# Final norm's sum of squares: the first six columns accumulated on GpSimd instead of TensorE, with the semaphore hand-offs between ScalarE, GpSimd and TensorE

A Trainium2 kernel in raw Bass, reviewed for correctness before it was run.

## The reference

~~~python
import jax, jax.numpy as jnp
from jax import lax
import numpy as np
import math
D_MODEL = 1024
BATCH = 1
SEQ = 512
DEPTH = 1
CHUNK = 64
MIX_WIDTH = D_MODEL
CONV_W = MIX_WIDTH // 2
LRU_W = MIX_WIDTH - CONV_W
N_CONV_HEADS = 8
N_LRU_HEADS = 8
CONV_HD = CONV_W // N_CONV_HEADS
LRU_HD = LRU_W // N_LRU_HEADS
SHORT_CONV_K = 3
LRU_CONV_K = 4
LRU_C = 8.0
N_IN = 3 * CONV_W + 2 * LRU_W
PEER_HEADS = 8
PEER_TOPK = 16
N_KEYS = 128
N_EXPERTS = N_KEYS * N_KEYS
PEER_DK = 128
PEER_DK_HALF = PEER_DK // 2
PEER_BLOCK = 128
EPS = 1e-6
def rmsnorm(x, g):
    x32 = x.astype(jnp.float32)
    y = x32 * lax.rsqrt(jnp.mean(x32 * x32, axis=-1, keepdims=True) + EPS)
    return y.astype(x.dtype) * g
def head_rmsnorm(y, g, n_heads):
    b, s, w = y.shape
    yh = y.reshape(b, s, n_heads, w // n_heads).astype(jnp.float32)
    yh = yh * lax.rsqrt(jnp.mean(yh * yh, axis=-1, keepdims=True) + EPS)
    return yh.reshape(b, s, w).astype(y.dtype) * g
def modulate(h, shift, scale):
    return h * (1.0 + scale[:, None, :]) + shift[:, None, :]
def causal_dwconv(x, w):
    k_w = w.shape[0]
    s = x.shape[1]
    xp = jnp.pad(x, ((0, 0), (k_w - 1, 0), (0, 0)))
    out = xp[:, 0:s] * w[0]
    for k in range(1, k_w):
        out = out + xp[:, k:k + s] * w[k]
    return out
def rg_lru(xr, w_r, b_r, w_i, b_i, lam):
    b, s, _ = xr.shape
    xh = xr.reshape(b, s, N_LRU_HEADS, LRU_HD)
    r = jax.nn.sigmoid(jnp.einsum('bshi,hij->bshj', xh, w_r) + b_r).astype(jnp.float32)
    i = jax.nn.sigmoid(jnp.einsum('bshi,hij->bshj', xh, w_i) + b_i).astype(jnp.float32)
    log_a = -LRU_C * r * jax.nn.softplus(-lam.astype(jnp.float32))
    a = jnp.exp(log_a)
    u = jnp.sqrt(-jnp.expm1(2.0 * log_a)) * (i * xh.astype(jnp.float32))
    def combine(e1, e2):
        a1, b1 = e1
        a2, b2 = e2
        return a1 * a2, a2 * b1 + b2
    _, h = lax.associative_scan(combine, (a, u), axis=1)
    return h.reshape(b, s, LRU_W).astype(xr.dtype)
def peer(h, w_q, sub_keys, expert_u, expert_v):
    b, s, d = h.shape
    t = b * s
    hb = h.reshape(t // PEER_BLOCK, PEER_BLOCK, d)
    kk = PEER_TOPK * PEER_TOPK
    def block(xb):
        p = xb.shape[0]
        q = (xb @ w_q).reshape(p, PEER_HEADS, 2, PEER_DK_HALF)
        sc = jnp.einsum('phcd,hcnd->phcn', q, sub_keys).astype(jnp.float32)
        top_s, top_i = lax.top_k(sc, PEER_TOPK)
        cand_s = (top_s[:, :, 0, :, None] + top_s[:, :, 1, None, :]).reshape(p, PEER_HEADS, kk)
        cand_i = (top_i[:, :, 0, :, None] * N_KEYS + top_i[:, :, 1, None, :]).reshape(p, PEER_HEADS, kk)
        best_s, best_pos = lax.top_k(cand_s, PEER_TOPK)
        idx = jnp.take_along_axis(cand_i, best_pos, axis=-1)
        g = jax.nn.softmax(best_s, axis=-1)
        u_sel = expert_u[idx]
        act = jax.nn.gelu(jnp.einsum('phkd,pd->phk', u_sel, xb), approximate=False)
        coef = (g * act.astype(jnp.float32)).astype(xb.dtype)
        return jnp.einsum('phk,phkd->pd', coef, expert_v[idx])
    return lax.map(block, hb).reshape(b, s, d)
def first_inputs(seed: int = 0) -> dict:
    key = jax.random.key(seed)
    ks = jax.random.split(key, 24)
    f32 = jnp.float32
    L = DEPTH
    def nrm(k, shape, scale):
        return jax.random.normal(k, shape, f32) * scale
    a8 = jax.random.uniform(ks[13], (L, N_LRU_HEADS, LRU_HD), f32, 0.9, 0.999)
    a_base = a8 ** (1.0 / LRU_C)
    lru_lambda = jnp.log(a_base) - jnp.log1p(-a_base)
    return {
        "x": nrm(ks[0], (BATCH, SEQ, D_MODEL), 1.0),
        "c": nrm(ks[1], (BATCH, D_MODEL), 1.0),
        "w_ada": nrm(ks[2], (L, D_MODEL, 6 * D_MODEL), 0.5 * D_MODEL ** -0.5),
        "b_ada": nrm(ks[3], (L, 6 * D_MODEL), 0.02),
        "norm1_g": 1.0 + nrm(ks[4], (L, D_MODEL), 0.02),
        "w_in": nrm(ks[5], (L, D_MODEL, N_IN), D_MODEL ** -0.5),
        "conv_a_w": nrm(ks[6], (L, SHORT_CONV_K, CONV_W), SHORT_CONV_K ** -0.5),
        "conv_b_w": nrm(ks[7], (L, LRU_CONV_K, LRU_W), LRU_CONV_K ** -0.5),
        "conv_b_b": nrm(ks[8], (L, LRU_W), 0.02),
        "w_r": nrm(ks[9], (L, N_LRU_HEADS, LRU_HD, LRU_HD), LRU_HD ** -0.5),
        "b_r": nrm(ks[10], (L, N_LRU_HEADS, LRU_HD), 0.02),
        "w_i": nrm(ks[11], (L, N_LRU_HEADS, LRU_HD, LRU_HD), LRU_HD ** -0.5),
        "b_i": nrm(ks[12], (L, N_LRU_HEADS, LRU_HD), 0.02),
        "lru_lambda": lru_lambda,
        "gn_a": 1.0 + nrm(ks[14], (L, CONV_W), 0.02),
        "gn_b": 1.0 + nrm(ks[15], (L, LRU_W), 0.02),
        "w_out": nrm(ks[16], (L, MIX_WIDTH, D_MODEL), MIX_WIDTH ** -0.5),
        "norm2_g": 1.0 + nrm(ks[17], (L, D_MODEL), 0.02),
        "w_q": nrm(ks[18], (L, D_MODEL, PEER_HEADS * PEER_DK), D_MODEL ** -0.5),
        "sub_keys": nrm(ks[19], (L, PEER_HEADS, 2, N_KEYS, PEER_DK_HALF), PEER_DK_HALF ** -0.5),
        "expert_u": nrm(ks[20], (L, N_EXPERTS, D_MODEL), D_MODEL ** -0.5),
        "expert_v": nrm(ks[21], (L, N_EXPERTS, D_MODEL), PEER_HEADS ** -0.5),
        "final_g": 1.0 + nrm(ks[22], (D_MODEL,), 0.02),
    }
def first_block(x, c, w_ada, b_ada, norm1_g, w_in, conv_a_w, conv_b_w, conv_b_b,
              w_r, b_r, w_i, b_i, lru_lambda, gn_a, gn_b, w_out,
              norm2_g, w_q, sub_keys, expert_u, expert_v, final_g):
    c_act = jax.nn.silu(c)
    for l in range(DEPTH):
        ada = c_act @ w_ada[l] + b_ada[l]
        sh1, sc1, g1, sh2, sc2, g2 = jnp.split(ada, 6, axis=-1)
        h = modulate(rmsnorm(x, norm1_g[l]), sh1, sc1)
        z = h @ w_in[l]
        gate_b, gate_c, xa, xr, gr = jnp.split(
            z, [CONV_W, 2 * CONV_W, 3 * CONV_W, 3 * CONV_W + LRU_W], axis=-1)
        y_a = gate_b * causal_dwconv(gate_c * xa, conv_a_w[l])
        xr = causal_dwconv(xr, conv_b_w[l]) + conv_b_b[l]
        y_b = rg_lru(xr, w_r[l], b_r[l], w_i[l], b_i[l], lru_lambda[l]) * jax.nn.gelu(gr)
        y = jnp.concatenate([head_rmsnorm(y_a, gn_a[l], N_CONV_HEADS),
                             head_rmsnorm(y_b, gn_b[l], N_LRU_HEADS)], axis=-1) @ w_out[l]
        x = x + g1[:, None, :] * y
        h = modulate(rmsnorm(x, norm2_g[l]), sh2, sc2)
        x = x + g2[:, None, :] * peer(h, w_q[l], sub_keys[l], expert_u[l], expert_v[l])
    return rmsnorm(x, final_g)
MIX_WIDTH_2 = D_MODEL
MOBA_WIDTH = MIX_WIDTH_2 // 2
MOBA_HEAD_DIM = 64
MOBA_HEADS = MOBA_WIDTH // MOBA_HEAD_DIM
MOBA_BLOCK = 256
MOBA_TOPK = 3
QUERY_CHUNK = 128
GDN_WIDTH = MIX_WIDTH_2 - MOBA_WIDTH
GDN_HEAD_DIM = 128
GDN_HEADS = GDN_WIDTH // GDN_HEAD_DIM
GDN_CONV = 4
GDN_CHUNK = 64
IN_SPLITS = (MOBA_WIDTH,) * 4 + (GDN_WIDTH,) * 4 + (GDN_HEADS, GDN_HEADS)
IN_WIDTH = sum(IN_SPLITS)
RMS_EPS = 1e-6
NEG_INF = -1e30
def rms_norm(x, w):
    xf = x.astype(jnp.float32)
    y = xf * lax.rsqrt(jnp.mean(xf * xf, axis=-1, keepdims=True) + RMS_EPS)
    return (y * w.astype(jnp.float32)).astype(x.dtype)
def alibi_slopes(n_heads):
    start = 2.0 ** (-8.0 / n_heads)
    return jnp.asarray(start ** np.arange(1, n_heads + 1), dtype=jnp.float32)
def moba_attention(q, k, v):
    B, T, H, dh = q.shape
    nb = -(-T // MOBA_BLOCK)
    pad = nb * MOBA_BLOCK - T
    n_qc = T // QUERY_CHUNK
    k_sel = min(MOBA_TOPK, nb - 1)
    scale = dh ** -0.5
    slopes = alibi_slopes(H)
    qh = q.transpose(0, 2, 1, 3)
    pad_cfg = ((0, 0), (0, pad), (0, 0), (0, 0))
    kb = jnp.pad(k, pad_cfg).reshape(B, nb, MOBA_BLOCK, H, dh).transpose(0, 3, 1, 2, 4)
    vb = jnp.pad(v, pad_cfg).reshape(B, nb, MOBA_BLOCK, H, dh).transpose(0, 3, 1, 2, 4)
    kbar = jnp.mean(kb.astype(jnp.float32), axis=3)
    blk_off = jnp.arange(MOBA_BLOCK)
    head_idx = jnp.arange(H)[:, None, None]
    def chunk_attend(step):
        bi = step // n_qc
        q0 = (step % n_qc) * QUERY_CHUNK
        own = q0 // MOBA_BLOCK
        qc = lax.dynamic_slice_in_dim(qh[bi], q0, QUERY_CHUNK, axis=1)
        kb_b, vb_b = kb[bi], vb[bi]
        t_pos = q0 + jnp.arange(QUERY_CHUNK)
        k_own = lax.dynamic_index_in_dim(kb_b, own, axis=1, keepdims=False)
        v_own = lax.dynamic_index_in_dim(vb_b, own, axis=1, keepdims=False)
        dist_own = (t_pos[:, None] - (own * MOBA_BLOCK + blk_off)[None, :]).astype(jnp.float32)
        logit_own = (jnp.einsum('hqd,hkd->hqk', qc, k_own).astype(jnp.float32) * scale
                     - slopes[:, None, None] * dist_own)
        logit_own = jnp.where(dist_own >= 0, logit_own, NEG_INF)
        if k_sel == 0:
            p = jax.nn.softmax(logit_own, axis=-1).astype(v.dtype)
            return jnp.einsum('hqk,hkd->hqd', p, v_own)
        gate = jnp.einsum('hqd,hnd->hqn', qc.astype(jnp.float32), kbar[bi])
        gate = jnp.where(jnp.arange(nb) < own, gate, NEG_INF)
        _, sel = lax.top_k(gate, k_sel)
        k_g = kb_b[head_idx, sel]
        v_g = vb_b[head_idx, sel]
        s_sel = sel[..., None] * MOBA_BLOCK + blk_off
        dist_sel = (t_pos[None, :, None, None] - s_sel).astype(jnp.float32)
        logit_sel = (jnp.einsum('hqd,hqnkd->hqnk', qc, k_g).astype(jnp.float32) * scale
                     - slopes[:, None, None, None] * dist_sel)
        valid = (jnp.arange(k_sel) < own)[None, None, :, None]
        logit_sel = jnp.where(valid, logit_sel, NEG_INF).reshape(H, QUERY_CHUNK, k_sel * MOBA_BLOCK)
        p = jax.nn.softmax(jnp.concatenate([logit_sel, logit_own], axis=-1), axis=-1).astype(v.dtype)
        p_sel = p[..., :k_sel * MOBA_BLOCK].reshape(H, QUERY_CHUNK, k_sel, MOBA_BLOCK)
        p_own = p[..., k_sel * MOBA_BLOCK:]
        return (jnp.einsum('hqnk,hqnkd->hqd', p_sel, v_g)
                + jnp.einsum('hqk,hkd->hqd', p_own, v_own))
    out = lax.map(chunk_attend, jnp.arange(B * n_qc))
    out = out.reshape(B, n_qc, H, QUERY_CHUNK, dh).transpose(0, 1, 3, 2, 4)
    return out.reshape(B, T, H * dh)
def causal_depthwise_conv(x, w):
    K, C = w.shape
    return lax.conv_general_dilated(
        x, w[:, None, :].astype(x.dtype), window_strides=(1,), padding=((K - 1, 0),),
        dimension_numbers=('NWC', 'WIO', 'NWC'), feature_group_count=C)
def l2_normalize(x):
    return x * lax.rsqrt(jnp.sum(x * x, axis=-1, keepdims=True) + RMS_EPS)
def gated_delta_rule(q, k, v, g, beta):
    B, T, H, dk = q.shape
    dv = v.shape[-1]
    C = GDN_CHUNK
    nc = T // C
    q = l2_normalize(q) * (dk ** -0.5)
    k = l2_normalize(k)
    def chunks(t):
        return t.reshape(B, nc, C, H, -1).transpose(1, 0, 3, 2, 4)
    q, k, v = chunks(q), chunks(k), chunks(v)
    beta = beta.reshape(B, nc, C, H).transpose(1, 0, 3, 2)
    gc = jnp.cumsum(g.reshape(B, nc, C, H).transpose(1, 0, 3, 2), axis=-1)
    causal = jnp.tril(jnp.ones((C, C), dtype=bool))
    strict = jnp.tril(jnp.ones((C, C), dtype=bool), -1)
    decay = jnp.exp(jnp.where(causal, gc[..., :, None] - gc[..., None, :], -jnp.inf))
    k_beta = k * beta[..., None]
    a = jnp.where(strict, jnp.einsum('nbhid,nbhjd->nbhij', k_beta, k) * decay, 0.0)
    eye = jnp.eye(C, dtype=jnp.float32)
    t_inv = lax.linalg.triangular_solve(a + eye, jnp.broadcast_to(eye, a.shape),
                                        left_side=True, lower=True, unit_diagonal=True)
    u = t_inv @ (v * beta[..., None])
    w = t_inv @ (k_beta * jnp.exp(gc)[..., None])
    intra = jnp.where(causal, jnp.einsum('nbhid,nbhjd->nbhij', q, k) * decay, 0.0)
    q_dec = q * jnp.exp(gc)[..., None]
    k_dec = k * jnp.exp(gc[..., -1:] - gc)[..., None]
    g_last = jnp.exp(gc[..., -1])
    def step(S, xs):
        q_i, k_i, u_i, w_i, intra_i, gl = xs
        v_new = u_i - w_i @ S
        o = q_i @ S + intra_i @ v_new
        S = S * gl[..., None, None] + jnp.einsum('bhcd,bhce->bhde', k_i, v_new)
        return S, o
    S0 = jnp.zeros((B, H, dk, dv), dtype=jnp.float32)
    _, o = lax.scan(step, S0, (q_dec, k_dec, u, w, intra, g_last))
    return o.transpose(1, 0, 3, 2, 4).reshape(B, T, H, dv)
def hybrid_layer(x, norm_pre_w, w_in, conv_w, a_log, dt_bias, gdn_norm_w, w_out, norm_post_w):
    B, T, _ = x.shape
    h = rms_norm(x, norm_pre_w)
    proj = h @ w_in.astype(x.dtype)
    split_at = list(np.cumsum(IN_SPLITS)[:-1])
    a_q, a_k, a_v, a_z, d_q, d_k, d_v, d_z, d_b, d_a = jnp.split(proj, split_at, axis=-1)
    heads_a = lambda t: t.reshape(B, T, MOBA_HEADS, MOBA_HEAD_DIM)
    moba_out = moba_attention(heads_a(a_q), heads_a(a_k), heads_a(a_v)) * jax.nn.silu(a_z)
    qkv = jax.nn.silu(causal_depthwise_conv(jnp.concatenate([d_q, d_k, d_v], axis=-1), conv_w))
    g_q, g_k, g_v = jnp.split(qkv, 3, axis=-1)
    heads_b = lambda t: t.reshape(B, T, GDN_HEADS, GDN_HEAD_DIM).astype(jnp.float32)
    beta = jax.nn.sigmoid(d_b.astype(jnp.float32))
    g = -jnp.exp(a_log.astype(jnp.float32)) * jax.nn.softplus(
        d_a.astype(jnp.float32) + dt_bias.astype(jnp.float32))
    o = gated_delta_rule(heads_b(g_q), heads_b(g_k), heads_b(g_v), g, beta)
    gdn_out = rms_norm(o, gdn_norm_w).reshape(B, T, GDN_WIDTH).astype(x.dtype) * jax.nn.silu(d_z)
    mixed = jnp.concatenate([moba_out, gdn_out], axis=-1) @ w_out.astype(x.dtype)
    return x + rms_norm(mixed, norm_post_w)
def second_inputs(seed: int = 0) -> dict:
    key = jax.random.key(seed)
    ks = jax.random.split(key, 9)
    f32 = jnp.float32
    x = jax.random.normal(ks[0], (BATCH, SEQ, D_MODEL), f32)
    norm_pre_w = 1.0 + 0.05 * jax.random.normal(ks[1], (DEPTH, D_MODEL), f32)
    w_in = jax.random.normal(ks[2], (DEPTH, D_MODEL, IN_WIDTH), f32) * D_MODEL ** -0.5
    conv_w = jax.random.normal(ks[3], (DEPTH, GDN_CONV, 3 * GDN_WIDTH), f32) * GDN_CONV ** -0.5
    a_log = jnp.log(jax.random.uniform(ks[4], (DEPTH, GDN_HEADS), f32, minval=1.0, maxval=16.0))
    dt = jnp.exp(jax.random.uniform(ks[5], (DEPTH, GDN_HEADS), f32,
                                    minval=math.log(1e-3), maxval=math.log(1e-1)))
    dt_bias = dt + jnp.log(-jnp.expm1(-dt))
    gdn_norm_w = 1.0 + 0.05 * jax.random.normal(ks[6], (DEPTH, GDN_HEAD_DIM), f32)
    w_out = jax.random.normal(ks[7], (DEPTH, MIX_WIDTH_2, D_MODEL), f32) * MIX_WIDTH_2 ** -0.5
    norm_post_w = 1.0 + 0.05 * jax.random.normal(ks[8], (DEPTH, D_MODEL), f32)
    return {"x": x, "norm_pre_w": norm_pre_w, "w_in": w_in, "conv_w": conv_w,
            "a_log": a_log, "dt_bias": dt_bias, "gdn_norm_w": gdn_norm_w,
            "w_out": w_out, "norm_post_w": norm_post_w}
def second_block(x, norm_pre_w, w_in, conv_w, a_log, dt_bias, gdn_norm_w, w_out, norm_post_w):
    for layer in range(DEPTH):
        x = hybrid_layer(x, norm_pre_w[layer], w_in[layer], conv_w[layer], a_log[layer],
                         dt_bias[layer], gdn_norm_w[layer], w_out[layer], norm_post_w[layer])
    return x
def setup_inputs(seed=0):
    out = dict(first_inputs(seed))
    for name, value in second_inputs(seed + 1).items():
        if name != "x":
            out[name + "_2"] = value
    return out
def reference(
    x, c, w_ada, b_ada, norm1_g, w_in, conv_a_w, conv_b_w, conv_b_b, w_r, b_r, w_i, b_i,
    lru_lambda, gn_a, gn_b, w_out, norm2_g, w_q, sub_keys, expert_u, expert_v, final_g,
    norm_pre_w_2, w_in_2, conv_w_2, a_log_2, dt_bias_2, gdn_norm_w_2, w_out_2, norm_post_w_2,
):
    x = first_block(
        x, c, w_ada, b_ada, norm1_g, w_in, conv_a_w, conv_b_w, conv_b_b, w_r, b_r, w_i, b_i,
        lru_lambda, gn_a, gn_b, w_out, norm2_g, w_q, sub_keys, expert_u, expert_v, final_g,
    )
    return second_block(
        x, norm_pre_w_2, w_in_2, conv_w_2, a_log_2, dt_bias_2, gdn_norm_w_2, w_out_2,
        norm_post_w_2,
    )
_drawn_inputs = setup_inputs
def setup_inputs(seed=0):
    import zlib
    import numpy as np
    out = dict(_drawn_inputs(seed))
    spreads = {}
    factors = {'norm1_g': 3.989, 'b_r': 8.0, 'b_i': 8.0, 'gn_a': 7.615, 'gn_b': 7.588, 'norm2_g': 5.241}
    for name, (base, spread) in spreads.items():
        noise = np.random.default_rng([zlib.crc32(name.encode()), seed]).standard_normal(out[name].shape)
        drawn = base * np.exp(spread * noise) if base else spread * noise
        out[name] = __import__('jax').numpy.asarray(drawn.astype(out[name].dtype))
    for name, factor in factors.items():
        out[name] = (out[name] * factor).astype(out[name].dtype)
    return out
~~~

## The kernel before

This version passed the check below.

Parts that the change does not touch are left out, as marked.

~~~python
from contextlib import ExitStack
import concourse.bass as bass
from concourse import mybir
P = 128
D = 1024
KC = D // P
T = 512
TB = T // P
F32 = mybir.dt.float32
F32R = mybir.dt.float32r
U32 = mybir.dt.uint32
ALU = mybir.AluOpType
ACT = mybir.ActivationFunctionType
AX_X = mybir.AxisListType.X
EPS = 1e-6
HEADS = 8
TOPK = 16
N_KEYS = 128
LOWEST = -3.0e38
RAW = 4
SPLIT = 2
U_IN = 0
U_OUT = U_IN + 20
U_Q = U_OUT + 8
U_EU = U_Q + 8
U_EV = U_EU + N_KEYS
U_IN2 = U_EV + N_KEYS
U_OUT2 = U_IN2 + 32
U_END = U_OUT2 + 8
QUAD = 4
WT = 32
GROUP = 4
ONEHOT = 16
TOK_PER_UNIT = 8
TD = 384
GT = TD // P
TB_ORDER = (3, 0, 1, 2)
SLOTS = 128
BANDS = ((0, 2, 16, 0), (2, 2, 8, 32), (4, 4, 4, 48), (8, 8, 2, 64))
SUMS = 80
RING_U = 8
RING = 11
COLS = {}
# ... lines 44 to 49 left out
N_COLS = _n
GH = 4
LEVELS = 7
MH = 8
# ... lines 54 to 139 left out
JOBS, READERS = {}, []
# ... lines 141 to 193 left out
def build(nc, A, out):
    with ExitStack() as ctx:
        def sb(name, shape, dt=F32):
            return ctx.enter_context(nc.sbuf_tensor(name, shape, dt))
        def sem(name):
            return ctx.enter_context(nc.semaphore(name))
        PS = ctx.enter_context(nc.psum_tensor("PS", [P, 8, 512], F32))
# ... lines 201 to 213 left out
        ARENA = 31136
# ... lines 215 to 266 left out
        S = region("S", 0, TB * HEADS * 2, N_KEYS)
# ... lines 268 to 285 left out
        topv = region("topv", 18688, 16, TOPK)
        topi = region("topi", 18944, 16, TOPK, dt=U32)
        bestv = region("bestv", 23312, TB * HEADS, TOPK)
        bestp = region("bestp", 19584, HEADS, TOPK, dt=U32)
        pickf = region("pickf", 19968, 2, 128)
        zs = region("zs", 23824, 2, TB * HEADS)
        routed_sb = [region(f"routed{i}", 20240 + 384 * i, 3, 128) for i in range(TB)]
        routeT = region("routeT", 21776, 3, TD)
        row_f = region("row_f", 22928, 1, 128)[:, 0, :]
        row_i = region("row_i", 23056, 1, 128, dt=U32)[:, 0, :]
        dots = region("dots", 23888, 1, SLOTS)[:, 0, :]
        dgel = region("dgel", 24016, 1, SLOTS)[:, 0, :]
        gate_q = region("gate_q", 0, 2, QUAD * TD)
        gel_q = region("gel_q", 3072, 2, QUAD * TD)
        craw = region("craw", 8192, 2, TD)
        cv = region("cv", 0, 12, T)
        th2 = region("th2", 6144, 2, T)
        AT = region("AT", 6144, TB, 512)
        IT = region("IT", 8192, TB, 512)
        Dm = region("Dm", 10240, TB, 512)
        Dq = region("Dq", 10240, TB, 512)
        DTm = region("DTm", 12288, TB, 512)
        M1 = region("M1", 14336, 2, 512)
        AO = region("AO", 15360, 2, 512)
        KBd = region("KBd", 16384, 1, 512)[:, 0, :]
        KB = raw[:, 0, :].rearrange("p (a b) -> p a b", a=2)
        VB = raw[:, 1, :].rearrange("p (a b) -> p a b", a=2)
        avt = raw[:, 2:4, :].rearrange("p a (b c) -> p (a b) c", b=2)
        aq = region("aq", 18432, 4, T)
        ak = region("ak", 20480, 4, T)
        av = region("av", 22528, 4, T)
        masks = region("masks", 28184, LEVELS, P)
        ND = region("ND", 29080, 1, 512)[:, 0, :]
        state = region("state", 29592, 1, 512)[:, 0, :]
        cin = region("cin", 30104, 2, 516)
        az = region("az", 24600, 4, T)
        dz012 = region("dz012", 16896, 3, T)
        dz = [dz012[:, 0, :], dz012[:, 1, :], dz012[:, 2, :], region("dz3", 30104, 1, T)[:, 0, :]]
        L = region("L", 22528, 3, 512)
        PT = [region("PT0", 24064, 1, 512)[:, 0, :], region("PT1", 30616, 1, 512)[:, 0, :]]
        rr = region("rr", 29592, 1, 512)[:, 0, :]
        xsq = rr
        gres = region("gres", 12288, GH, T)
        otok = cv[:, 8:12, :]
        gscratch = region("gscratch", 10240, 4, P)
        mx = region("mx", 0, KC, T)
        end_sq = region("end_sq", 6144, 2, T)
        small2 = sb("small2", [P, 496])
        ba_hi = sb("ba_hi", [P, KC, 8], F32R)
        ba_lo = sb("ba_lo", [P, KC, 8], F32R)
        def cols2(at, n):
            return small2[:, at:at + n]
        ba = cols2(0, 32)
        beta, dx, dax, dexp, dz_, dt1, dt2, dacc, rate = (cols2(32 + 16 * i, 16) for i in range(9))
        gcum = cols2(176, 48)
        egcum = cols2(224, 48)
        ngc = cols2(272, 16)
        bge = cols2(288, 16)
        ealog = cols2(304, 4)
        hgdn = cols2(308, 1)
        nmax = cols2(320, 32)
        gsum = cols2(464, 16)
        grms = cols2(480, 16)
        psum_ = cols2(352, 32)
        prec = cols2(384, 32)
        hc2w = cols2(416, 48)
        def h4(ap):
            return ap.rearrange("p (h n) -> p h n", h=GH)
        LO, HI = slice(0, 64), slice(64, 128)
        def inverse(tb):
            return h4(Dq[:, tb, 0:256])
        def turned_inverse(tb):
            return h4(Dq[:, tb, 256:512])
        def dram(name, shape):
            return nc.dram_tensor(name, shape, F32).ap()
        gates_d = dram("gates_d", [N_KEYS // QUAD, P, TD // WT, QUAD * WT])
        gel_d = dram("gel_d", [N_KEYS // QUAD, P, QUAD, TD])
        consts_in = sem("consts_in")
        x_in = sem("x_in")
        ada_in = [sem(f"ada_in{i}") for i in range(4)]
        ada_used = sem("ada_used")
        ada_used_pe = sem("ada_used_pe")
        ada_acc = sem("ada_acc")
        keys_in = sem("keys_in")
        blocks_in = sem("blocks_in")
# ... lines 371 to 376 left out
        ada_done = sem("ada_done")
        sq_ready = sem("sq_ready")
        sq_used = sem("sq_used")
        sum_ready = sem("sum_ready")
        rms_ready = sem("rms_ready")
# ... lines 382 to 451 left out
        gsq_ready = sem("gsq_ready")
        sq_added = sem("sq_added")
        g_root = sem("g_root")
        g_scaled = sem("g_scaled")
# ... lines 456 to 519 left out
        NQ = N_KEYS // QUAD
        SCORED_AFTER = {2: 0, 4: 1, 6: 2, 7: 3}
        N0 = 12
        PE_SHARE = (2,)
        ADA_IN = {6: 4, 8: 5, 12: 6, 14: 7, U_OUT + 4: 8, U_OUT + 6: 9, U_Q + 3: 10, U_Q + 5: 11}
        WEIGHTED_AT = {U_OUT + 2: 8, U_OUT + 4: 9}
        Y_ORDER = (0, 1, 4, 5, 6, 2, 7, 3)
        Y_SQUARE = (11, 14, 14, 15, 16, 17, 17, 20)
        Y_SUM = (12, 15, 15, 16, 16, 17, 17, 20)
        Y_INV = (13, 16, 16, 20, 20, 18, 18, 20)
        Y_INV_FIRST = {17: (3, 4)}
        Y_SPREAD = (16, 17, 17, 18, 18, 20, 20, 20)
        FIRST_PAIR = ((0, 0), (0, 1), (1, 0), (0, 2), (1, 1), (0, 3), (1, 2), (1, 3),
                      (0, 4), (0, 5), (1, 4), (0, 6), (1, 5), (0, 7), (1, 6), (1, 7))
        NEXT_PAIR = ((0, 0), (0, 1), (1, 0), (0, 2), (1, 1), (0, 3), (1, 2), (0, 4), (1, 3),
                     (0, 5), (1, 4), (0, 6), (1, 5), (0, 7), (1, 6), (1, 7))
        GATE_BANKS = ((3, 4), (6, 7))
        X_ORDER = (0, 1, 2, 3, 4, 5, 6, 7)
        X_BANK = (6, 7, 0, 1, 2, 3, 4, 5)
        VT_ACT, VT_DVE = (0, 2, 4, 1), (6, 7, 3, 5)
        S_BANK = (6, 1)
        END_SPREAD = 11
        END_POOL = (0, 1, 2)
        END_DVE = (0, 1, 2, 3, 4, 5, 6, 7)
        END_ORDER = (0, 1, 3, 2, 4, 5, 6, 7)
        GATES = 5
        N1 = 75
        N2 = 122
        GATES_IN = [[g for g in range(TD // GROUP) if (N2 - N1 - 1) * g // (TD // GROUP) == k - 1] for k in range(N2 - N1)]
        FIRST_ROW = 10
        DOTS_A, DOTS_B = 72, 51
        POINTS = 3 * 18
        DOTS_IN_ROUTING = [4 + (POINTS - 4) * d // DOTS_A for d in range(DOTS_A)]
        DOTS_IN_U = [(TD // GROUP) * d // DOTS_B for d in range(DOTS_B)]
        SUMS_FROM, SUMS_TO = 3, 126
        SUMS_IN_V = [SUMS_FROM + (SUMS_TO - SUMS_FROM) * d // SLOTS for d in range(SLOTS)]
# ... lines 556 to 599 left out
        def _(sp_):
            def unit(u, src):
                if u >= RAW:
                    sp_.wait_ge(*lowered(u - RAW))
# ... lines 604 to 614 left out
            for u in range(SPLIT):
                unit(u, A["w_in"][u])
            for h in range(2, 4):
                ada_half(h)
            sp_.dma_start(ba_w, A["w_ba"]).then_inc(ba_in, 16)
            for u in range(SPLIT, RAW):
                unit(u, A["w_in"][u])
            for h in range(4, 6):
                ada_half(h)
# ... lines 624 to 628 left out
            for u in range(RAW, 20):
                unit(u, A["w_in"][u])
                if u in (8, 10, 14, 16):
                    ada_half({8: 6, 10: 7, 14: 8, 16: 9}[u])
            for u in range(U_OUT, U_Q):
                unit(u, A["w_out"][u - U_OUT])
            for u in range(U_Q, U_EU):
                unit(u, A["w_q"][u - U_Q])
                if u - U_Q in (2, 3):
                    ada_half(8 + u - U_Q)
# ... lines 639 to 658 left out
            for k in range(2):
                unit(U_EV + k, A["expert_v"][k])
            quad(1, 1)
            for k in range(2, RAW):
                unit(U_EV + k, A["expert_v"][k])
            for b in range(2):
                sp_.wait_ge(gel_st[b], 16 * (N_KEYS // 4))
# ... lines 666 to 676 left out
            for k in range(QUAD):
                unit(U_EV + N_KEYS - QUAD + k, A["expert_v"][N_KEYS - QUAD + k])
            for w in range(32):
                unit(U_IN2 + w, A["w_in2"][w])
            for w in range(8):
                if w == 2:
                    sp_.wait_ge(pv_done, MH * TB)
                    sp_.wait_ge(wu_ready, TB)
                unit(U_OUT2 + w, A["w_out2"][w])
            for c in END_ORDER:
                if c in END_POOL:
# ... lines 688 to 693 left out
        def _(pool):
# ... lines 695 to 744 left out
                odd = masks[:, n, :].rearrange("p (m e r) -> p m e r", e=2, r=b)[:, :, 1, :]
                chain.link(pool.memset(odd, 1.0))
                chain.link(pool.affine_select(out=odd, in_=odd, compare_op=ALU.is_ge, fill=0.0, base=0,
                                              pattern=[[-2 * b, P // (2 * b)], [0, b]], channel_multiplier=1))
                chain.link(pool.affine_select(out=odd, in_=odd, compare_op=ALU.is_ge, fill=0.0, base=b - 1,
                                              pattern=[[2 * b, P // (2 * b)], [0, b]], channel_multiplier=-1))
            pool.nop().then_inc(pool_made, 1)
            pool.nop()
            def fetch(s):
                last = reader_before(s)
                if s == 0:
                    pool.wait_ge(rows_known, 1)
                    pool.wait_ge(htok_ps, 1)
                if last is not None:
                    pool.wait_ge(rows_used, last + 1)
                elif DOTS_A <= s < SLOTS:
                    pool.wait_ge(routed_ready, GT)
                elif s >= SLOTS:
                    pool.wait_ge(gate_ps, TD // GROUP)
                table = A["expert_u_rows"] if s < SLOTS else A["expert_v"].rearrange("j i n -> (j i) n")
                pool.indirect_dma_start(out=rows[buffer(s)], out_offset=None, in_=table,
                                        in_offset=bass.IndirectOffsetOnAxis(ap=row_i[:, s % SLOTS:s % SLOTS + 1], axis=0)
                                        ).then_inc(rows_got[landed(s)], 16)
            fetched = 0
            for n in range(2 * N_KEYS):
                if n < N_KEYS or n % 4 != 3:
                    lower(U_EU + n, n)
                while fetched < 2 * SLOTS and fetched_at(fetched) <= n:
                    fetch(fetched)
                    fetched += 1
            assert fetched == 2 * SLOTS
            for u in range(U_IN2, U_IN2 + SPLIT):
                lower(u, u)
            for i in range(1, KC):
                pool.wait_ge(sq_ready, 24 + i + 1)
                if i > 1:
                    pool.wait_ge(sq_added, i - 1)
                pool.tensor_tensor(xsq, sq[:, 0, :] if i == 1 else xsq, sq[:, i % 2, :], ALU.add).then_inc(sq_added, 1)
            for st in STEPS2:
                kind, n, tb = st[0], st[1], st[-1]
                if st == ("X", 1, 3):
                    lower(U_IN2 + 33, 33)
                if kind == "unit" and U_IN2 + n + SPLIT < U_END:
                    if n != 31:
                        lower(U_IN2 + n + SPLIT, n + SPLIT)
                    if 2 <= n < 10:
                        if n == 2:
                            pool.wait_ge(rinv_ready, 11)
                            pool.wait_ge(alo_ready, 32)
                            pool.wait_ge(sq_ready, 32)
                        pool.tensor_tensor(xres[:, n - 2, :], xres[:, n - 2, :], rinv, ALU.mult).then_inc(x1_ready, 1)
                if kind == "mask":
                    if n == 0 and tb == 0:
                        pool.wait_ge(at_ready, TB)
                        pool.wait_ge(pool_made, 4)
                    if n or tb >= 2:
                        before = (n, tb - 2) if tb >= 2 else (n - 1, tb + 2)
                        if before[0]:
                            wait_full(pool, "m", *before)
                        else:
                            pool.wait_ge(d_ready, TB + before[1] + 1)
                    pool.tensor_tensor(h4(AO[:, tb % 2, :]), h4(AT[:, tb, :]),
                                       masks[:, n, :].unsqueeze(1).to_broadcast([P, GH, P]), ALU.mult).then_inc(ao_ready, 1)
            for i, c in enumerate(END_POOL):
                pool.wait_ge(mx_ready, KC + i + 1)
                pool.wait_ge(x_ready, 24)
                pool.tensor_tensor(xres[:, c, :], xres[:, c, :], mx[:, c, :], ALU.add).then_inc(x1_ready, 1)
        @block.tensor
        def _(pe):
            def linear(u, k, bank, r=None, split=None, order=range(KC), between=None, n_tok=T):
                pe.wait_ge(hi_split, u + 1 if r is None else r + (u + 1))
                own = PS[:, bank, 0:n_tok]
                for i, c in enumerate(order):
                    if split is not None:
                        pe.wait_ge(alo_ready, split + i + 1)
                    w = w_hi[:, k % SPLIT, c * P:(c + 1) * P]
                    pe.matmul(own, w, act_hi[:, c, 0:n_tok], start=(i == 0), stop=False)
                    pe.matmul(own, w, act_lo[:, c, 0:n_tok], start=False, stop=False)
                    if between:
                        between(i, c)
                if r is None:
                    pe.wait_ge(*lowered(u))
                else:
                    pe.wait_ge(lo_split, r + (u + 1))
                for i, c in enumerate(order):
                    mm = pe.matmul(own, w_lo[:, k % SPLIT, c * P:(c + 1) * P], act_hi[:, c, 0:n_tok],
                                   start=False, stop=(i == KC - 1))
                mm.then_inc(unit_done, 1)
            def linear_pair(u, banks, steps, split, before=None):
# ... lines 834 to 849 left out
            def idle_products(count, bank):
                for _ in range(count):
                    pe.matmul(PS[:, bank, 0:P], ones[:, :], ones[:, :], start=True, stop=True)
            def token_sums(src, bank, start, stop):
                for q in range(TB):
                    mm = pe.matmul(PS[:, bank, q:q + 1], src[:, q * P:(q + 1) * P], ones[:, 0:1],
                                   start=(start and q == 0), stop=stop, skip_group_check=True)
                return mm
            def norm_back(n, b):
                pe.wait_ge(rinv_ready, n)
                for q in range(TB):
                    mm = pe.matmul(PS[:, b, q * P:(q + 1) * P], hinv[:, 0, q:q + 1].to_broadcast([P, P]), ident[:, :],
                                   start=True, stop=True)
                mm.then_inc(spread_ps, 1)
            def squares(first, count, index, mat):
                for c in range(count):
                    square_sum(first, c, count, index, mat)
            def square_sum(first, c, count, index, mat):
                if index >= 2 and c == 0:
                    pe.wait_ge(rms_ready, index - 1)
                pe.wait_ge(sq_ready, first + c + 1)
                mm = pe.matmul(PS[:, 6 + index % 2, :], mat[:, :], sq[:, (first + c) % 2, :],
                               start=(c == 0), stop=(c == count - 1))
                mm.then_inc(sq_used, 1)
                if c == count - 1:
                    pe.wait_ge(sq_used, first + count)
                    pe.nop().then_inc(sum_ready, 1)
            def head_sum(i):
                index, n = 1 + i, 8 + i
                if index >= 2:
                    pe.wait_ge(rms_ready, index - 1)
                pe.wait_ge(sq_ready, n + 1)
                pair = halves[:, :].rearrange("p (a b) -> p a b", a=2)[:, :, 0]
                for q in range(TB):
                    mm = pe.matmul(PS[:, 6 + index % 2, 2 * q:2 * q + 2], sq[:, n % 2, q * P:(q + 1) * P], pair,
                                   start=True, stop=True)
                mm.then_inc(sq_used, 1)
                pe.wait_ge(sq_used, n + 1)
                pe.nop().then_inc(sum_ready, 1)
            def head_spread(i):
# ... lines 890 to 892 left out
                for q in range(TB):
                    mm = pe.matmul(PS[:, 3 + i % 2, q * P:(q + 1) * P], tmp[:, i % 2, q * P:(q + 1) * P], ident[:, :],
                                   start=True, stop=True)
                mm.then_inc(spread_ps, 1)
            def ada_half(h):
# ... lines 898 to 908 left out
                for n in range(4):
                    mm = pe.matmul(PS[:, 5, 4 * h + n:4 * h + n + 1], acc[:, h % 2, n * P:(n + 1) * P], ones[:, 0:1],
                                   start=True, stop=True)
                mm.then_inc(ada_done, 1)
            pe.wait_ge(pool_made, 2)
            for n in range(36):
                pe.matmul(PS[:, 7, 0:P], ones[:, :], ones[:, :], start=True, stop=True)
            for c in range(8):
                pe.wait_ge(sq_ready, c + 1)
                mm = token_sums(sq[:, c % 2, :], 6, c == 0, c == 7)
                mm.then_inc(sq_used, 1)
            pe.wait_ge(sq_used, 8)
            pe.nop().then_inc(sum_ready, 1)
            ada_half(0)
# ... lines 923 to 938 left out
            for u in range(2, U_OUT):
# ... lines 940 to 955 left out
                if GATES <= u < GATES + 4:
# ... lines 957 to 964 left out
                    r_bank, i_bank = GATE_BANKS[g % 2]
                    pe.matmul(PS[:, r_bank, :], bd_r[:, g, :], xc[:, g, :], start=True, stop=True)
                    pe.matmul(PS[:, i_bank, :], bd_i[:, g, :], xc[:, g, :], start=True, stop=True).then_inc(gates_ps, 1)
            def last_heads(i):
                if i == 1:
# ... lines 970 to 989 left out
            idle_products(4, U_Q % 3)
            pe.wait_ge(sq_used, 23)
            for q in range(TB):
                pe.matmul(PS[:, 7, q:q + 1], rms[:, 0, q * P:(q + 1) * P], ones[:, 0:1], start=(q == 0), stop=False,
                          skip_group_check=True)
            pe.wait_ge(sq_ready, 24)
            mm = token_sums(sq[:, 1, :], 7, False, True)
            mm.then_inc(sq_used, 1)
            pe.wait_ge(sq_used, 24)
            pe.nop().then_inc(sum_ready, 1)
            idle_products(3, U_Q % 3)
# ... lines 1001 to 1068 left out
            with pe.Fori(0, (N_KEYS - N2) // 2) as r:
                for k in range(2):
                    pe.wait_ge(gelu_done, r * 2 + (N2 + k - 1))
                    linear(U_EU + N2 + k, k, k, r * 2, n_tok=TD)
            def experts(b, k, r=None, start=False, stop=False):
                at = (lambda v: v) if r is None else (lambda v: r * 4 + v)
                n = U_EV + b + 1
# ... lines 1076 to 1087 left out
                for q in range(GT):
                    for half in range(2):
                        mm = pe.matmul(PS[:, 2 * q + half, :], coef(act_hi, k)[:, q, :],
                                       w_lo[:, k % SPLIT, 512 * half:512 * half + 512], start=False, stop=stop,
                                       skip_group_check=True)
                mm.then_inc(unit_done, 1)
            pe.wait_ge(gelu_done, N_KEYS)
# ... lines 1095 to 1109 left out
            def heads(name, lhs, rhs, at=None):
                b = bank(*name)
                wait_free(pe, *name)
                for h in range(GH):
                    mm = pe.matmul(PS[:, b, h * P:(h + 1) * P], lhs(h), rhs(h), start=True, stop=True)
                full(mm, *name)
            def quarters(name, *pieces):
                b = bank(*name)
                wait_free(pe, *name)
                for h in range(GH):
                    for to, lhs, rhs in pieces:
                        mm = pe.matmul(PS[to, b, 64 * h:64 * h + 64], lhs[:, h, :], rhs[:, h, :], start=True, stop=True)
                full(mm, *name)
            def both_sums(i, c):
                if i == 0:
                    pe.wait_ge(fg_ready, 1)
                pe.wait_ge(sq_ready, 24 + i + 1)
                mm = pe.matmul(PS[:, 7, :], fin2[:, c, :], sq[:, i % 2, :], start=(i == 0), stop=(i == KC - 1))
                mm.then_inc(sq_used, 1)
                if i == KC - 1:
                    pe.wait_ge(sq_added, KC - 1)
                    pe.matmul(PS[:, 6, :], ones[:, :], xsq, start=True, stop=True).then_inc(sq_added, 1)
                    pe.wait_ge(sq_used, 24 + KC)
                    pe.wait_ge(sq_added, KC)
                    pe.nop().then_inc(sum_ready, 2)
            def turned(name, src, n=4):
# ... lines 1136 to 1140 left out
            for st in STEPS2:
                kind, n, tb = st[0], st[1], st[-1]
                t = slice(tb * P, (tb + 1) * P)
                if kind == "unit":
                    if n == 0:
                        pe.wait_ge(x_ready, 11)
# ... lines 1147 to 1154 left out
                    elif n >= 34:
                        pe.wait_ge(mx_ready, n - 33)
                        pe.wait_ge(sq_ready, 40 + n - 33)
                    linear(U_IN2 + n, n, unit_bank(n), split={0: 24, 32: 32}.get(n), order=X_ORDER if n == 0 else range(KC),
                           between=both_sums if n == 0 else None)
# ... lines 1160 to 1176 left out
                if kind == "cumulate":
                    pe.wait_ge(rate_ready, 1)
                    wait_free(pe, "cum")
                    pe.matmul(PS[:, bank("cum"), 0:16], upper[:, :], rate, start=True, stop=True)
                    full(pe.matmul(PS[:, bank("cum"), 16:32], ones[:, :], rate, start=True, stop=True), "cum")
                if kind == "products":
                    pe.wait_ge(rows_in, tb + 1)
                    for name, src in (("gcr", 0), ("br", 1)):
                        wait_free(pe, name, tb)
                        full(pe.matmul(PS[:, bank(name, tb), :], ones[:, :], M1[:, src, :], start=True, stop=True), name, tb)
                    pe.wait_ge(norm_ready, 8)
                    heads(("kk", tb), lambda h: cv[:, 4 + h, t], lambda h: cv[:, 4 + h, t])
# ... lines 1189 to 1217 left out
                if kind == "scan":
# ... lines 1219 to 1225 left out
                    for h in range(GH):
                        o = PS[:, bank("o", tb), h * P:(h + 1) * P]
                        if tb:
                            pe.matmul(o, cv[:, h, t], h4(state)[:, h, :], start=True, stop=False)
                        mm = pe.matmul(o, h4(IT[:, tb, :])[:, h, :], h4(vn)[:, h, :], start=(tb == 0), stop=True)
                    full(mm, "o", tb)
                    if tb < TB - 1:
# ... lines 1233 to 1235 left out
                    pe.wait_ge(p_dve, 24)
                    turned(("av", tb), lambda m: av[:, m, t])
                if kind == "gturn":
                    for h in range(GH):
                        wait_free(pe, "gt", h)
                        for q in range(TB):
                            pe.wait_ge(g_scaled, 4 * q + h + 1)
                            mm = pe.transpose(PS[:, bank("gt", h), q * P:(q + 1) * P], otok[:, h, q * P:(q + 1) * P], ident[:, :])
                        full(mm, "gt", h)
                if kind == "both_logits":
                    m, qb = n // 8, n // 2 % 4
                    if n:
                        pe.wait_ge(l_ready, n)
                    else:
                        pe.wait_ge(rms_ready, 20)
                        pe.wait_ge(p_dve, 20)
                        pe.wait_ge(p_dve, 32)
                    for e in range(2):
                        s64 = slice(64 * e, 64 * e + 64)
                        pe.matmul(PS[:, S_BANK[e], 0:(qb + 1) * P], aq[s64, m, qb * P:(qb + 1) * P],
                                  ak[s64, m, 0:(qb + 1) * P], start=True, stop=True).then_inc(s_full, 1)
                if kind == "turn":
                    pe.wait_ge(p_ready, n + 1)
                    if n:
                        pe.wait_ge(pt_ready, n)
                    for kb in range(n // 2 % 4 + 1):
                        mm = pe.transpose(PS[:, 7, kb * P:(kb + 1) * P], L[:, n % 3, kb * P:(kb + 1) * P], ident[:, :])
                    mm.then_inc(pt_full, 1)
                if kind == "pv":
                    m, qb = n // 8, n // 2 % 4
                    if n == 1:
                        pe.wait_ge(p_dve, 32)
                        pe.wait_ge(avt_ready, TB)
                    if n % 8 == 1 and m:
                        pe.wait_ge(om_ready, m)
                    pe.wait_ge(pt_ready, n + 1)
                    for kb in range(qb + 1):
                        for e in range(2):
                            mm = pe.matmul(PS[64 * e:64 * e + 64, 0, qb * P:(qb + 1) * P],
                                           avt[:, kb, P * m + 64 * e:P * m + 64 * e + 64], PT[e][:, kb * P:(kb + 1) * P],
                                           start=(kb == 0), stop=(kb == qb))
                    mm.then_inc(pv_done, 2)
                if kind == "msum":
                    pe.wait_ge(sq_ready, 40 + n + 1)
                    token_sums(end_sq[:, n % 2, :], 6, n == 0, n == KC - 1).then_inc(sq_used, 1)
                    if n == KC - 1:
                        pe.wait_ge(sq_used, 40 + KC)
                        pe.nop().then_inc(sum_ready, 1)
                        idle_products(5, 2)
                        pe.wait_ge(rinv_ready, 21)
                        for q in range(TB):
                            mm = pe.matmul(PS[:, 7, q * P:(q + 1) * P], hinv[:, 0, q:q + 1].to_broadcast([P, P]), ident[:, :],
                                           start=True, stop=True)
                        mm.then_inc(spread_ps, 1)
        @block.scalar
        def _(act):
            chain = Chain(act, act_chain)
            def upper_part(u, k, r=None):
                at = (lambda v: v) if r is None else (lambda v: r + v)
                if r is None:
                    act.wait_ge(raw_in[k % RAW], 16 * (u // RAW + 1))
                else:
                    act.wait_ge(raw_in[k % RAW], r * (16 // RAW) + 16 * (u // RAW + 1))
                if r is not None or u >= SPLIT:
                    act.wait_ge(unit_done, at(u - SPLIT + 1))
                act.activation(w_hi[:, k % SPLIT, :], raw[:, k % RAW, :], ACT.Copy).then_inc(hi_split, 1)
            def square(n, src):
                if n >= 2:
                    act.wait_ge(sq_used, n - 1)
                act.activation(sq[:, n % 2, :], src, ACT.Square).then_inc(sq_ready, 1)
            def root(index, width):
                act.wait_ge(sum_ready, index + 1)
                if index >= 2:
                    act.wait_ge(rinv_ready, index - 1)
                act.activation(rms[:, index % 2, :], PS[:, 6 + index % 2, :], ACT.Sqrt, bias=eps,
                               scale=1.0 / width).then_inc(rms_ready, 1)
            def head_root(i):
                act.wait_ge(sum_ready, 2 + i)
                if i >= 1:
                    act.wait_ge(rinv_ready, i)
                act.activation(hrms[:, i % 2, :], PS[:, 6 + (1 + i) % 2, 0:8], ACT.Sqrt, bias=eps,
                               scale=1.0 / 64).then_inc(rms_ready, 1)
            def spread(i):
                act.wait_ge(rinv_ready, 2 + i)
                if i >= 2:
                    act.wait_ge(spread_ps, i)
                act.activation(tmp[:, i % 2, :].rearrange("p (a b) -> p a b", b=64),
# ... lines 1323 to 1422 left out
            for c in range(8):
# ... lines 1424 to 1426 left out
                if c in SCORED_AFTER:
                    score_copy(SCORED_AFTER[c])
            def expert_act(u, k, r=None, first=False):
                at = (lambda v: v) if r is None else (lambda v: r + v)
                act.wait_ge(unit_done, at(U_EU + u + 1))
# ... lines 1432 to 1515 left out
            for i, c in enumerate(X_ORDER):
                act.wait_ge(x_ready, 8 + i + 1)
                act.activation(act_hi[:, c, :], xres[:, c, :], ACT.Copy, scale=fgain[:, c:c + 1]).then_inc(ahi_ready, 1)
                if i >= 2:
                    act.wait_ge(sq_added, max(1, i - 2))
                square(24 + i, xres[:, c, :])
            root(10, D)
# ... lines 1523 to 1526 left out
            for st in STEPS2:
                kind, n, tb = st[0], st[1], st[-1]
                t = slice(tb * P, (tb + 1) * P)
                if kind == "unit":
# ... lines 1531 to 1539 left out
                    if n >= 32:
                        c = n - 32
                        if c >= 2:
                            act.wait_ge(sq_used, 40 + c - 1)
                        act.activation(end_sq[:, c % 2, :], PS[:, unit_bank(n), :], ACT.Square).then_inc(sq_ready, 1)
                        for i in ((0, KC - 1) if c == 0 else (c,) if c < KC - 1 else ()):
                            act.activation(xres[:, i, :], xres[:, i, :], ACT.Copy, scale=col("fin", i)).then_inc(x_ready, 1)
# ... lines 1547 to 1648 left out
        def _(dve):
# ... lines 1650 to 1856 left out
            def add_square(c):
                dve.wait_ge(sq_ready, 16 + c + 1)
                if c:
                    dve.wait_ge(sq_used, 16 + c)
                    ins = v.tensor_tensor(rms[:, 0, :], rms[:, 0, :], sq[:, c % 2, :], ALU.add)
                else:
                    dve.wait_ge(rinv_ready, 9)
                    ins = v.tensor_copy(rms[:, 0, :], sq[:, 0, :])
                ins.then_inc(sq_used, 1)
            for c in range(8):
                if U_OUT + c in WEIGHTED_AT:
# ... lines 1868 to 2081 left out
            dve.wait_ge(rms_ready, 12)
            v.reciprocal(rr, rms[:, 1, :]).then_inc(rinv_ready, 1)
            dve.wait_ge(rinv_ready, 12)
            v.tensor_tensor(rr, rr, rinv, ALU.mult).then_inc(rr_ready, 1)
            dve.wait_ge(rr_ready, 1)
            def per_head(dst, name, scalars, at, ops=(ALU.mult,), second=None, last=None):
# ... lines 2088 to 2093 left out
            for st in STEPS2:
                kind, n, tb = st[0], st[1], st[-1]
                t = slice(tb * P, (tb + 1) * P)
                if kind == "conv":
                    if n < 12:
# ... lines 2099 to 2101 left out
                        else:
                            dve.wait_ge(pads_ready, 1)
                        v.tensor_tensor(cin[:, n % 2, 3:515], PS[:, unit_bank(n), :], rr, ALU.mult).then_inc(p_dve, 1)
                    if n < 12:
                        w = [hc2w[:, 12 * k + n:12 * k + n + 1] for k in range(4)]
# ... lines 2107 to 2119 left out
                if kind == "unit" and 12 <= n < 32:
# ... lines 2121 to 2124 left out
                    else:
                        dst = ak[:, n - 16, :] if n < 20 else av[:, n - 20, :] if n < 24 else \
                            az[:, n - 24, :] if n < 28 else dz[n - 28]
                        if n == 31:
                            dve.wait_ge(conv_done, 12)
                        v.tensor_tensor(dst, PS[:, n % 2, :], rr, ALU.mult).then_inc(p_dve, 1)
                if kind == "unit" and n >= 32:
                    c = n - 32
                    dve.wait_ge(sq_ready, 40 + c + 1)
                    v.tensor_scalar(mx[:, c, :], PS[:, unit_bank(n), :], col("post2", c), None, ALU.mult).then_inc(mx_ready, 1)
                if (kind == "unit" and 25 <= n < 32) or (kind == "values" and n == 0):
# ... lines 2136 to 2141 left out
                if kind == "rates":
                    wait_full(dve, "ba")
                    dve.wait_ge(cv_ready, 12)
                    v.tensor_tensor(th2[0:8, 0, :], PS[0:8, bank("ba"), :], rr[0:8, :], ALU.mult).then_inc(ba_row, 1)
                    dve.wait_ge(ba_row, 1)
                    freed(dve.nop(), "ba")
# ... lines 2148 to 2305 left out
                if kind == "logits":
# ... lines 2307 to 2316 left out
                    dve.wait_ge(l_ready, n + 1)
                    v.tensor_reduce(nmax[:, n:n + 1], L[:, n % 3, 0:w], AX_X, ALU.max, negate=True).then_inc(nm_ready, 1)
                if kind == "probs":
                    w = (n // 2 % 4 + 1) * P
# ... lines 2321 to 2353 left out
def kernel(**inputs):
# ... lines 2355 to 2385 left out
    for name, v in e.items():
        arrays[f"in_{name}"] = _np.ascontiguousarray(v)
        aps[name] = nc.dram_tensor(f"in_{name}", v.shape, F32, kind="ExternalInput").ap()
    out = nc.dram_tensor("out_0", (D, T), F32, kind="ExternalOutput").ap()
# ... lines 2390 to 2393 left out
~~~

## The change

The last RMS norm needs the per-token sum of eight squared output columns. So far TensorE ran a set of small `token_sums` matmuls after each column. The change has GpSimd add squares 0 to 5 into `end_sum`, a buffer laid over the no longer needed `rr`, while the output projection runs. TensorE then reduces that one sum and the last two squares, which takes most of the small matmuls out of its stream.

~~~diff
--- before.py
+++ after.py
@@ -324,8 +324,9 @@
         L = region("L", 22528, 3, 512)
         PT = [region("PT0", 24064, 1, 512)[:, 0, :], region("PT1", 30616, 1, 512)[:, 0, :]]
         rr = region("rr", 29592, 1, 512)[:, 0, :]
         xsq = rr
+        end_sum = rr
         gres = region("gres", 12288, GH, T)
         otok = cv[:, 8:12, :]
         gscratch = region("gscratch", 10240, 4, P)
         mx = region("mx", 0, KC, T)
@@ -783,8 +784,19 @@
             for st in STEPS2:
                 kind, n, tb = st[0], st[1], st[-1]
                 if st == ("X", 1, 3):
                     lower(U_IN2 + 33, 33)
+                if kind == "unit" and 34 <= n < 39:
+                    k = n - 33
+                    pool.wait_ge(sq_ready, 40 + k + 1)
+                    if k > 1:
+                        pool.wait_ge(sq_added, KC + k - 1)
+                    else:
+                        pool.wait_ge(sq_added, KC)
+                    pool.tensor_tensor(end_sum, end_sq[:, 0, :] if k == 1 else end_sum, end_sq[:, k % 2, :],
+                                       ALU.add).then_inc(sq_added, 1)
+                    pool.wait_ge(sq_added, KC + k)
+                    pool.nop().then_inc(sq_used, 2 if k == 1 else 1)
                 if kind == "unit" and U_IN2 + n + SPLIT < U_END:
                     if n != 31:
                         lower(U_IN2 + n + SPLIT, n + SPLIT)
                     if 2 <= n < 10:
@@ -1274,11 +1286,14 @@
                             mm = pe.matmul(PS[64 * e:64 * e + 64, 0, qb * P:(qb + 1) * P],
                                            avt[:, kb, P * m + 64 * e:P * m + 64 * e + 64], PT[e][:, kb * P:(kb + 1) * P],
                                            start=(kb == 0), stop=(kb == qb))
                     mm.then_inc(pv_done, 2)
-                if kind == "msum":
+                if kind == "msum" and n == 5:
+                    pe.wait_ge(sq_added, KC + 5)
+                    token_sums(end_sum, 6, True, False)
+                if kind == "msum" and n >= 6:
                     pe.wait_ge(sq_ready, 40 + n + 1)
-                    token_sums(end_sq[:, n % 2, :], 6, n == 0, n == KC - 1).then_inc(sq_used, 1)
+                    token_sums(end_sq[:, n % 2, :], 6, False, n == KC - 1).then_inc(sq_used, 1)
                     if n == KC - 1:
                         pe.wait_ge(sq_used, 40 + KC)
                         pe.nop().then_inc(sum_ready, 1)
                         idle_products(5, 2)
~~~

## The check

The check is the build for the chip, then a run in the instruction-level simulator with its race detector on. The run must end, and the outputs must be finite and agree with the reference within bounds. The ways it can end:

A. it passes
B. a data race: two accesses to the same memory (SBUF, PSUM or DRAM) that nothing orders, a PSUM bank conflict among them
C. a semaphore race: a wait that different increments can meet, or an increment or clear that is not ordered with a wait and can change what the wait sees
D. deadlock or hang: instructions wait on each other for ever, whether the build finds the cycle, the simulator stops, or the run times out
E. NaN or inf turns up in an output or on the way
F. wrong values: finite, but they differ from the reference by more than the check allows
G. a read of memory that was never written or still holds another tile's data, or an access out of bounds
H. the build refuses the kernel: no space, an operand or instruction that the hardware rules do not allow, or a check of the builder such as low-precision accumulation
I. the chip stops the program with an error

## The review, before the run

**`sq_used`, the place that deserves the least trust.** It stands at 40 when the output projection starts. Previously only TensorE raised it from there, once per `msum`. Now GpSimd adds 2 at k=1 and 1 at each of k=2..5, which brings it to 46. TensorE adds 1 at `msum` 6 and 1 at `msum` 7, for 48. The closing `pe.wait_ge(sq_used, 40 + KC)` therefore adds up.

ScalarE's waits before overwriting `end_sq[:, c % 2, :]` are `40 + c - 1`:
- c=2 needs 41 and c=3 needs 42. Both are met by k=1, which read both slots.
- c=4 needs 43 (k=2), c=5 needs 44 (k=3), and c=6 needs 45 (k=4).
- c=7 needs 46, meant to be met by k=5.

The last wait has two possible suppliers. GpSimd's 46th count comes from `pool.nop().then_inc(sq_used, ...)`, after `pool.wait_ge(sq_added, KC + k)`. TensorE's `msum` 5 waits `pe.wait_ge(sq_added, KC + 5)`. That count comes from the add itself, not from the nop behind it.

`msum` 6 then needs only `sq_ready` 47, the square for c=6, which needed `sq_used` 45. So at value 45 the GpSimd nop of k=5 and TensorE's `then_inc(sq_used, 1)` of `msum` 6 are unordered. Either one can meet ScalarE's wait for 46.

No other edge closes this. GpSimd's `lower` for unit 39 is issued at n=37, before k=5, and unit 39 on TensorE waits only for `mx_ready` 6 and `sq_ready` 46.

The data would be safe either way, because both increments follow the k=5 add. A detector that wants each wait to have a determined supplier would still object. The earlier use of this semaphore by two engines was ordered: `pe.wait_ge(sq_used, 23)` stands before TensorE's 24th count. Here the equivalent `pe.wait_ge(sq_used, 46)` is absent.

**`sq_added`.** GpSimd raises it to 7 and TensorE to 8 in `both_sums`. GpSimd waits for `KC` before its next add, then raises it to 9..13. The increments are ordered and the waits exact.

**`end_sum` memory.** It shares 29592..30104 with `rr`, `xsq` and `state`. The first write waits for `sq_ready` 42, hence for the square of unit 33 and for TensorE finishing that unit. The projection needs the GDN result, so the scan's reads of `state` come earlier in TensorE's order. The visible DVE reads of `rr` end with units up to 31 and with `rates`. No later user whose place is shown overlaps the range.

**`end_sq` reads.** The GpSimd add completes, `sq_added` rises, GpSimd waits for it, and only then does the nop release the slot. This closes the slot reuse. TensorE reads slot 0 for 6 and slot 1 for 7 after `sq_ready` 47 and 48.

**Deadlock.** At n=34 GpSimd waits for the square of unit 33 before lowering unit 36. Units 34 and 35 were lowered at n=32 and n=33. Each later k waits on an earlier unit's square, and that square's slot was released by an earlier k. `msum` 5 already had to follow unit 37. No cycle appears.

**PSUM bank 6.** `token_sums(end_sum, 6, True, False)` starts the bank with q=0 only. The Trainium skill's page on PSUM says that clears the bank's written bits in the quadrants, so q=1..3 overwrite. `msum` 6 and 7 then accumulate. The bank was already reserved through these units.

**Values and legality.** Squares 0..5 plus 6 and 7 cover all eight columns once. The fp32 in-place add repeats the accepted `xsq` form, touches only SBUF, and fully writes `end_sum` at k=1. Increments of 2 are already used for `sum_ready` and `pv_done`.

Chances: A 0.36, B 0.05, C 0.52, D 0.02, E 0.01, F 0.02, G 0.01, H 0.01, I 0.00

Forecast: C.

## The result

The version failed with a semaphore race.

~~~text
SemaphoreRace: Activation (I-10910) waits for semaphore $122 sq_used >= 46, which can be met by Pool (I-2277) (incremented it to 46) and also by PE (I-8886) (incremented it to 47): on hardware the wait may pass after either.
~~~

## The repair

A later version passed the same check. Against the failing version:

~~~diff
--- before.py
+++ after.py
@@ -788,20 +788,18 @@
                 if kind == "unit" and 34 <= n < 39:
                     k = n - 33
                     pool.wait_ge(sq_ready, 40 + k + 1)
                     if k > 1:
                         pool.wait_ge(sq_added, KC + k - 1)
                     else:
                         pool.wait_ge(sq_added, KC)
                     pool.tensor_tensor(end_sum, end_sq[:, 0, :] if k == 1 else end_sum, end_sq[:, k % 2, :],
                                        ALU.add).then_inc(sq_added, 1)
-                    pool.wait_ge(sq_added, KC + k)
-                    pool.nop().then_inc(sq_used, 2 if k == 1 else 1)
                 if kind == "unit" and U_IN2 + n + SPLIT < U_END:
                     if n != 31:
                         lower(U_IN2 + n + SPLIT, n + SPLIT)
                     if 2 <= n < 10:
                         if n == 2:
                             pool.wait_ge(rinv_ready, 11)
                             pool.wait_ge(alo_ready, 32)
                             pool.wait_ge(sq_ready, 32)
                         pool.tensor_tensor(xres[:, n - 2, :], xres[:, n - 2, :], rinv, ALU.mult).then_inc(x1_ready, 1)
@@ -1288,19 +1286,19 @@
                                            start=(kb == 0), stop=(kb == qb))
                     mm.then_inc(pv_done, 2)
                 if kind == "msum" and n == 5:
                     pe.wait_ge(sq_added, KC + 5)
                     token_sums(end_sum, 6, True, False)
                 if kind == "msum" and n >= 6:
                     pe.wait_ge(sq_ready, 40 + n + 1)
                     token_sums(end_sq[:, n % 2, :], 6, False, n == KC - 1).then_inc(sq_used, 1)
                     if n == KC - 1:
-                        pe.wait_ge(sq_used, 40 + KC)
+                        pe.wait_ge(sq_used, 42)
                         pe.nop().then_inc(sum_ready, 1)
                         idle_products(5, 2)
                         pe.wait_ge(rinv_ready, 21)
                         for q in range(TB):
                             mm = pe.matmul(PS[:, 7, q * P:(q + 1) * P], hinv[:, 0, q:q + 1].to_broadcast([P, P]), ident[:, :],
                                            start=True, stop=True)
                         mm.then_inc(spread_ps, 1)
         @block.scalar
         def _(act):
@@ -1549,19 +1547,19 @@
                     if 24 <= n < 32:
                         if n >= 26:
                             act.wait_ge(z_done, n - 25)
                         act.wait_ge(p_dve, n + 1)
                         src = az[:, n - 24, :] if n < 28 else dz[n - 28]
                         act.activation(tmp[:, n % 2, :], src, ACT.Tanh, scale=0.5).then_inc(z_th, 1)
                     if n >= 32:
                         c = n - 32
                         if c >= 2:
-                            act.wait_ge(sq_used, 40 + c - 1)
+                            act.wait_ge(sq_added, KC + max(c - 2, 1))
                         act.activation(end_sq[:, c % 2, :], PS[:, unit_bank(n), :], ACT.Square).then_inc(sq_ready, 1)
                         for i in ((0, KC - 1) if c == 0 else (c,) if c < KC - 1 else ()):
                             act.activation(xres[:, i, :], xres[:, i, :], ACT.Copy, scale=col("fin", i)).then_inc(x_ready, 1)
                 if kind == "tanh":
                     act.wait_ge(conv_done, n + 1)
                     if n >= 2:
                         act.wait_ge(cv_ready, n - 1)
                     act.activation(th2[:, n % 2, :], cvp(n), ACT.Tanh).then_inc(th_ready, 1)
                 if kind == "square":
~~~

## Which parts matter

Each of these was run through the same check:

- only the part of the repair at lines 797 to 798 (from `pool.wait_ge(sq_added, KC + k)`) of the failing version: deadlocked ("DeadlockException: Deadlock detected! / simulate(): machine quiescent with 14 timeline(s) still parked — deadlock: /   core 0 I-10871: parked on SemWait { wait: SyncWait { sync_type: semaphore, id: 122, ant_name: Some("sq_used"), wait_mode: sem_ge_imm, wait_value: Some(41), wait_reg: None }, receive_overhead_ns: 8 }")
- only the part of the repair at lines 1297 to 1297 (from `pe.wait_ge(sq_used, 40 + KC)`) of the failing version: failed with a semaphore race, as before
- only the part of the repair at lines 1558 to 1558 (from `act.wait_ge(sq_used, 40 + c - 1)`) of the failing version: passed the check

## Why

**The fault.** ScalarE guards the reuse of `end_sq` with `act.wait_ge(sq_used, 40 + c - 1)`. After the change, two engines raise `sq_used` above 40.

- GpSimd raises it in `pool.nop().then_inc(sq_used, 2 if k == 1 else 1)`: to 42 at k=1, then 43, 44, 45 and 46 for k=2 to 5.
- TensorE raises it by one at `msum` 6 and by one at `msum` 7, in `.then_inc(sq_used, 1)`.

The wait at c=7 asks for 46. It is meant to be met by the nop of k=5, but nothing places that nop before TensorE's first increment.

- TensorE's `msum` 5 waits for `pe.wait_ge(sq_added, KC + 5)`, which is 13. The fifth add raises that count itself. The nop comes after the add, behind GpSimd's own wait for the same 13.
- `msum` 6 then needs `sq_ready` 47, the square for c=6. ScalarE makes that square once `sq_used` is 45.

So at 45, with the fifth add complete, the GpSimd nop and TensorE's `msum` 6 increment are both free to come next. Either brings the count to 46. In the simulated run GpSimd came first and TensorE made it 47, which is what the message reports.

The waits for 41 to 45 are not ambiguous. TensorE cannot increment before the square for c=6, and that square lies behind the wait for 45.

**The repair.** The line that removes the fault is `act.wait_ge(sq_added, KC + max(c - 2, 1))`. Alone, it passed the check.

It asks for 9, 9, 10, 11, 12 and 13 at c=2 to 7. Square c-2 sits in the slot about to be overwritten. It is read by add k=c-2, except that add k=1 reads both square 0 and square 1. The wait therefore names the add that frees the slot. In this stretch only GpSimd raises `sq_added` in the code shown.

This is a real ordering rather than a silenced check. With it alone, the visible wait left on this part of `sq_used` is TensorE's `40 + KC`, which needs every increment: six from GpSimd and two from TensorE.

The other two parts are clean-up, and neither works alone.

- Removing GpSimd's wait and nop alone deadlocked on `sq_used` at 41. That is ScalarE's wait at c=2. The next increment left is TensorE's at `msum` 6, which needs `sq_ready` 47. ScalarE reaches that count only at c=6, behind the wait where it is parked. By the code shown, TensorE's unit 36 is stuck as well: its first wait is for `mx_ready` 3, and VectorE's third `mx_ready` waits for `sq_ready` 43.
- Changing TensorE's wait to 42 alone left the race, because ScalarE's wait for 46 and both of its suppliers were unchanged. The 42 is the right total only once GpSimd's six increments are gone.

Another repair would be `pe.wait_ge(sq_used, 46)` on TensorE before the `msum` 6 increment (not run).

**Not settled.** The order of steps in `STEPS2` is left out, so where `msum` 6 falls among the units is not visible.

## On a chip

By the code shown, only the checker objects. Either increment to 46 follows the completed fifth add, so ScalarE finds slot 1 free, `msum` 6 reads slot 0, and the closing wait for 48 still needs every increment. This rests on the code; no run on a chip is shown.

## The review in hindsight

The review was right, and it named the wait, the value and both suppliers. The deciding step was to look at what really releases TensorE: "That count comes from the add itself, not from the nop behind it." It followed that to `msum` 6 and found that the nop of k=5 and TensorE's increment can each move the count from 45 to 46. It also kept two questions apart, whether the data is safe and whether the wait has one determined supplier, and did not let the first close the second.

One statement is too strong: "unit 39 on TensorE waits only for `mx_ready` 6 and `sq_ready` 46". `linear` also waits for `hi_split` and `lowered`, and part of the unit branch is left out. The conclusion does not rest on it. The review does not say why it left 0.36 for passing; its text is conditional about the detector's rule and not about the order of events.

## What to carry to other kernels

When part of a reduction moves to another engine and both engines raise the same semaphore, a correct total is not enough. For each intermediate wait, ask whether an increment of the other engine can reach that value first. A count raised by a nop behind an instruction is not, by that alone, ordered with an engine released by that instruction's own count. Where possible, let the waiter use the semaphore that the reading instruction itself raises, and check that semaphore's suppliers in the same way. Change the waiter before or together with removing the old increments, and any total that counts them in the same step as the removal: removing them alone deadlocked here.
